# A change to a kernel

A Trainium2 kernel in raw Bass. Each change is traced through the code before it is run; then its result is given, and at the end why.

## The inputs

From the reference program:

~~~python
D_MODEL = 1024
BATCH = 1
SEQ = 256
DEPTH = 2
HEAD_DIM = 64
H_SB = 4
H_FOX = 4
H_MLA = 4
H_DIL = 4
N_HEADS_OUT = H_SB + H_FOX + H_MLA + H_DIL
D_MIX = N_HEADS_OUT * HEAD_DIM
Q_BLOCK = 128
ROPE_THETA = 10000.0
MLA_Q_LORA = 256
MLA_KV_LORA = 128
MLA_NOPE = 64
MLA_ROPE = 32
MLA_V = HEAD_DIM
DIL_BRANCHES = ((128, 1), (512, 4), (2048, 16))
N_BR = len(DIL_BRANCHES)
N_SB = 3 * H_SB * HEAD_DIM
N_FOX = 3 * H_FOX * HEAD_DIM + H_FOX
N_MLA = MLA_Q_LORA + MLA_KV_LORA + MLA_ROPE
N_DIL = 3 * N_BR * H_DIL * HEAD_DIM
N_IN = N_SB + N_FOX + N_MLA + N_DIL
N_GROUPS = 4
EXPERTS_PER_GROUP = 4
N_EXPERTS = N_GROUPS * EXPERTS_PER_GROUP
TOP_K = 2
D_EXPERT = 512
MOE_BLOCK = 256
LN_EPS = 1e-5
RMS_EPS = 1e-6
D_FF = ((8 * D_MODEL // 3 + 127) // 128) * 128
FFN_HALF = 0.5
N_SUB = 3
ML_HEADS = 4
ML_QK = D_MODEL // 2
ML_V = D_MODEL
ML_DK = ML_QK // ML_HEADS
ML_DV = ML_V // ML_HEADS
ML_CHUNK = 64
ML_IN = 2 * ML_QK + 2 * ML_V + 2 * ML_HEADS
MB_EXPAND = 2
MB_GROUPS = 4
def setup_inputs(seed=0):
    out = dict(first_inputs(seed))
    for name, value in second_inputs(seed + 1).items():
        if name != "x":
            out[name + "_2"] = value
    return out
def setup_inputs(seed=0):
    import zlib
    import numpy as np
    out = dict(_drawn_inputs(seed))
    spreads = {}
    factors = {'b_forget': 3.361,
     'g_cq': 7.152,
     'g_ckv': 5.346,
     'g_head': 4.293,
     'b_group': 8.0,
     'b_expert': 8.0,
     'mb_conv_b_2': 8.0,
     'mb_D_2': 3.714}
    for name, (base, spread) in spreads.items():
        noise = np.random.default_rng([zlib.crc32(name.encode()), seed]).standard_normal(out[name].shape)
        drawn = base * np.exp(spread * noise) if base else spread * noise
        out[name] = __import__('jax').numpy.asarray(drawn.astype(out[name].dtype))
    for name, factor in factors.items():
        out[name] = (out[name] * factor).astype(out[name].dtype)
    return out
~~~

## The kernel

This version passes the check below. Parts that the changes do not touch are left out, as marked.

~~~python
from contextlib import ExitStack, contextmanager
import math
import numpy as np
import concourse.bass as bass
from concourse import mybir
F32 = mybir.dt.float32
F32R = mybir.dt.float32r
ALU = mybir.AluOpType
ACT = mybir.ActivationFunctionType
AX = mybir.AxisListType.X
P = 128
RAW = 3
SPLIT = 2
PIECE = 2048
NEG = -1e30
LOG1P_SERIES_BELOW = 0.03
class Tally:
    def __init__(self):
        self.count, self.around = 0, []
    def at(self, more=0, times=1, per=1):
        value = times * ((self.count + more) // per)
# ... lines 22 to 24 left out
    def add(self, n=1):
        self.count += n
TALLIES = ("raw", "piece", "proj", "tr_act", "tr_dve", "turn", "row", "y", "mlp", "pe_step",
           "act_step", "dve_step", "head", "group", "gathered", "block", "even", "odd", "fixed", "chunk", "ada", "over", "root", "stick")
class Tallies:
    def __init__(self):
        self.raw, self.piece, self.proj = Tally(), Tally(), Tally()
# ... lines 32 to 36 left out
        self.pe_step, self.act_step, self.dve_step = Tally(), Tally(), Tally()
        self.all = (self.raw, self.piece, self.proj, self.tr_act, self.tr_dve, self.turn, self.row,
                    self.y, self.mlp, self.pe_step, self.act_step, self.dve_step, self.head, self.group,
# ... lines 40 to 46 left out
    def add(self, **more):
        for name, n in more.items():
            self.all[TALLIES.index(name)].add(n)
    @contextmanager
    def loop(self, engine, n, per):
        before = self.counts()
# ... lines 53 to 147 left out
def build(nc, A, out):
    S, D = A["x"].shape[1:]
    L = A["w_in"].shape[0]
    NT = S // P
    KD = D // P
    E, FE = A["w1"].shape[1], A["w1"].shape[3]
# ... lines 154 to 164 left out
    with ctx:
# ... lines 166 to 193 left out
        K4 = 4 * KD * S
        XTh = at("XTh", [P, KD, S], F32R, wide_at)
        XTl = at("XTl", [P, KD, S], F32R, wide_at + K4)
        OTh = at("OTh", [P, KD, S], F32R, feat_at)
        OTl = at("OTl", [P, KD, S], F32R, feat_at + K4)
        OT = [at(f"OT{part}", [P, KD, S], F32R, proj_at + 4 * part * (N_IN + 4)) for part in range(2)]
        MTh = at("MTh", [P, 2 * KD, S], F32R, feat_at)
        MTl = at("MTl", [P, 2 * KD, S], F32R, proj_at)
# ... lines 202 to 218 left out
        Xh = at("Xh", [P, NT, KD, P], F32R, feat_at + 4 * 4096)
        Xl = at("Xl", [P, NT, KD, P], F32R, Y_at)
# ... lines 221 to 234 left out
        c_wide = mid_all[:, 0:KD * 63].rearrange("p (k n) -> p k n", n=63)
# ... lines 236 to 238 left out
        rows = sb("rows", [P, L, D])
# ... lines 240 to 245 left out
        wr_h = ctx.enter_context(nc.sbuf_tensor("wr_h", [P, L, KD, 20], F32R))
        wr_l = ctx.enter_context(nc.sbuf_tensor("wr_l", [P, L, KD, 20], F32R))
# ... lines 248 to 254 left out
        g_cq, g_ckv, g_head = const("g_cq", L, 2), const("g_ckv", L), const("g_head", L, KD)
        ml_norm, mb_norm = const("ml_norm", KD), const("mb_norm", 16)
        conv_w, conv_b = const("conv_w", 4, 24), const("conv_b", 24)
        mb_head, D_skip = const("mb_head", 2, 32), const("D_skip", 16)
        c_feat = sb("c_feat", [P, KD])
# ... lines 260 to 274 left out
        w_router = temp[:, 0:L * KD * 20].rearrange("p (l k n) -> p l k n", l=L, k=KD)
# ... lines 276 to 283 left out
        raw_used = sem("raw_used")
# ... lines 285 to 316 left out
        ada_added = sem("ada_added")
# ... lines 318 to 418 left out
        N_BLOCKS = E + N_OVER
        TAKEN = [(0, 0), (0, 1)]
        for f in range(E - 1):
            TAKEN += [(f + 1, 0), (f + 1, 1), (f, 2)]
        TAKEN += [(E - 1, 2)]
# ... lines 424 to 439 left out
        def split_scalar(act, t, n=PIECE, raw_ahead=0):
# ... lines 441 to 446 left out
        def split_vector(dve, t, n=PIECE, raw_ahead=0):
# ... lines 448 to 467 left out
        def products_ready(eng, t, more=1):
            eng.wait_ge(piece_done, t.piece.at(more + SPLIT))
        KH = KD // 2
# ... lines 471 to 489 left out
        def project_tensor(pe, t, lhs, widths, depth=2, arrived=None, behind=None, narrow=None, single={}, between=None,
                           by_tile=None):
            first = t.piece.count
            for j, n in enumerate(widths):
# ... lines 494 to 497 left out
                for k in range(0 if j in single or (j == 0 and by_tile) else depth):
# ... lines 499 to 516 left out
                if j in single:
                    split_arrived(pe, t)
                    single[j](parts(t, n), 2 * (j % 2)).then_inc(piece_done, 1)
                    t.add(raw=1, piece=1)
                t.add(proj=1)
                if behind:
                    behind(j)
# ... lines 524 to 526 left out
        def project_move(eng, t, split, tt, widths, take, depth=2, behind=None, more=0,
                         single={}, beyond=()):
            first = t.piece.count
            def split_next():
                if not sizes:
                    return
                if t.piece.count + t.ahead - first in beyond:
                    t.add(raw=1)
                    if split is split_vector:
                        eng.wait_ge(raw_used, t.raw.at(RAW + t.ahead))
                split(eng, t, sizes.pop(0))
            sizes = [single.get(j, KH * n) for j, n in enumerate(widths) for _ in range(1 if j in single else depth)]
            sizes = (sizes + [PIECE] * more)[t.ahead:]
            depths = [1 if j in single else depth for j in range(len(widths))]
            for j, n in enumerate(widths):
                depth = depths[j]
                for k in range(depth):
                    split_next()
                    if k == depth - 1:
                        eng.wait_ge(piece_done, t.piece.at(1 + SPLIT + k))
                        take(j, ps[:, 2 * (j % 2) + tt, 0:n]).then_inc(proj_act if tt == 0 else proj_dve, 1)
                for k in range(depth):
                    used(t)
                t.add(proj=1)
                if behind:
                    behind(j)
# ... lines 553 to 670 left out
        def rsqrt_scalar(act, t, n):
# ... lines 672 to 675 left out
            t.add(act_step=1)
# ... lines 677 to 684 left out
        def softplus_vector(dve, t, n):
            u, e, l, s, m, o = (small[:, i, 0:n] for i in (0, 1, 2, 3, 4, 5))
            nc.vector.scalar_tensor_tensor(s, u, -1.0, u, ALU.mult, ALU.max).then_inc(dve_did, 1)
            t.add(dve_step=1, act_step=1)
            dve.wait_ge(act_did, t.act_step.at())
# ... lines 690 to 703 left out
        def softplus_scalar(act, t, n):
# ... lines 705 to 708 left out
            t.add(dve_step=1, act_step=1)
# ... lines 710 to 832 left out
        def mlp_up_tensor(pe, t, n, between=None):
            pieces, blocks = n // 256, n // P
            for m in range(2):
# ... lines 836 to 839 left out
                for i in range(pieces):
                    split_arrived(pe, t)
                    wh, wl = parts(t, n)
                    for f in range(blocks):
                        to = ps[:, 2 * m + f // 2, (f % 2) * S:(f % 2 + 1) * S]
                        columns = slice(f * P, (f + 1) * P)
                        for b in range(KD // pieces):
                            k = i * (KD // pieces) + b
                            last = product(to, (wh[:, b, columns], wl[:, b, columns]), (XTh[:, k, :], XTl[:, k, :]),
                                           start=(i == 0 and b == 0 and f % 2 == 0),
                                           stop=(i == pieces - 1 and b == KD // pieces - 1 and f % 2 == 1))
# ... lines 851 to 925 left out
            nc.vector.tensor_tensor(extra_l[k][:, :], ring[:, j, :], extra_h[k][:, :].bitcast(F32),
                                    ALU.subtract).then_inc(raw_used, 1)
# ... lines 928 to 939 stand in the diff
            by_row = w.rearrange("p k (i h n) -> p k h i n", h=2, n=512)
            for i in range(first, last):
                g, k = i // KD, i % KD
                if g < 4:
                    load_piece(sp, t, by_row[:, k, g % 2, 4 * (g // 2):4 * (g // 2) + 4, :])
                else:
                    load_piece(sp, t, w[:, 2 * k:2 * k + 2, 8 * D:9 * D])
        def ada_tensor(pe, t, first, last):
            for i in range(first, last):
                g, k = i // KD, i % KD
                part = sum(end < i for end in ADA_ENDS)
                opens, closes = i == ADA_STARTS[part], i == ADA_ENDS[part]
                if opens and ADA_BANKS[part] == 7:
# ... lines 953 to 955 left out
                for q in range(4):
# ... lines 957 to 959 left out
                    else:
                        j, m, feature = 1 + q % 2, 2, 2 * k + q // 2
                        start, stop = feature == 0, feature == KD - 1
                    at_column = 31 - ada_row(j, m) % 32
                    done_ = nc.tensor.matmul(ps[32 * j:32 * j + 32, ADA_BANKS[part], :], c_wide[:, feature, at_column:at_column + 32],
                                             piece[:, q, :], start=start, stop=stop)
                done_.then_inc(raw_used, 1)
# ... lines 967 to 969 left out
        def ada_vector(dve, t, l, part, ring_from=0):
            g = ADA_STARTS[part] // KD
            if part == 0:
                dve.wait_ge(raw_used, t.raw.at(RAW + 1))
            else:
                dve.wait_ge(raw_used, t.raw.at(RAW + RING.index(ADA_ENDS[part]) + 1 - ring_from))
            parts_ = [(slice(0, P), g % 2)] if g < 4 else [(slice(32, 64), 0), (slice(64, 96), 1)]
            for where, h in parts_:
                to = rows[where, l, h * 512:(h + 1) * 512]
                last = nc.vector.tensor_tensor(to, to, ps[where, ADA_BANKS[part], :], ALU.add)
            last.then_inc(ada_added, 1)
            t.add(ada=1)
# ... lines 982 to 992 left out
        def stage_scalar(act, t, first=False):
# ... lines 994 to 997 left out
            split_scalar(act, t)
            silu_scalar(act, t, 512)
            for _ in range(5):
                split_scalar(act, t)
# ... lines 1002 to 1004 left out
        def stage_vector(dve, t, first=False):
# ... lines 1006 to 1009 left out
            for _ in range(3):
                split_vector(dve, t)
            h_vector(dve, t, 512, 4)
            for _ in range(3):
                split_vector(dve, t)
# ... lines 1015 to 1039 left out
        def mlp_scalar(act, t, n):
            extra_scalar(act, t, 0, 0)
            split_scalar(act, t, raw_ahead=1)
            silu_scalar(act, t, 512)
            for _ in range(2):
                split_scalar(act, t, raw_ahead=1)
# ... lines 1046 to 1053 left out
            split_scalar(act, t, raw_ahead=1)
# ... lines 1055 to 1060 left out
        def mlp_vector(dve, t, n):
            extra_vector(dve, t, 0, 0, 1)
            split_vector(dve, t, raw_ahead=1)
            split_vector(dve, t, raw_ahead=1)
            h_vector(dve, t, 512, 3)
            split_vector(dve, t, raw_ahead=1)
# ... lines 1067 to 1074 left out
            split_vector(dve, t, raw_ahead=1)
# ... lines 1076 to 1079 left out
            for _ in range(3):
                used(t)
            t.add(mlp=1, raw=2)
# ... lines 1083 to 1092 stand in the diff
                    f, part = TAKEN[u - 4]
                    if part == 0:
                        sp.wait_ge(first_half_used, t.fixed.at(f + 1))
                    elif part == 1:
# ... lines 1097 to 1099 left out
                for m in range(2):
                    if k < 2:
                        w = A[("w1", "w3")[m]][l, e].rearrange("(p j) n -> p j n", j=KD)[:, 4 * k:4 * k + 4, :]
# ... lines 1103 to 1107 left out
            t.add(fixed=E)
# ... lines 1109 to 1151 left out
        def over_pool(pool, l):
# ... lines 1153 to 1159 left out
            for tt in range(NT):
                last = nc.gpsimd.tensor_tensor(Xl[:, tt, :, :], X[:, tt, :].rearrange("p (f j) -> p j f", j=KD),
# ... lines 1162 to 1167 left out
            for o in range(N_OVER):
                for c in range(6):
# ... lines 1170 to 1176 left out
                    pool.indirect_dma_start(over_w[n % 3], None, table,
                                            bass.IndirectOffsetOnAxis(ap=over_row[:, 4 * o + r:4 * o + r + 1], axis=0),
                                            bounds_check=L * E * 256 - 1, oob_is_err=False).then_inc(over_ready[n % 3], 16)
# ... lines 1180 to 1199 left out
        def expert_tensor(pe, t):
            for g, of in enumerate(GROUPS):
# ... lines 1202 to 1206 left out
                for j in range(KD):
# ... lines 1208 to 1220 left out
            def up(f, a):
                u = TAKEN.index((f, a))
# ... lines 1223 to 1225 left out
                for j in range(4 * a, 4 * a + 4):
                    for hf in range(2):
                        c = (j % 4) * 512 + hf * 256
                        last = nc.tensor.matmul(ps[64 * hf:64 * hf + 64, f % 2, :], columns[:, j, :],
                                                w[:, :, c:c + 256], start=(j == 0), stop=(j == KD - 1))
# ... lines 1231 to 1238 left out
            def down(f):
                u = TAKEN.index((f, 2))
# ... lines 1241 to 1253 left out
            def over_up(o, c):
# ... lines 1255 to 1258 left out
                for j in range(4 * a, 4 * a + 4):
                    for hf in range(2):
                        at_ = (j % 4) * 512 + hf * 256
                        last = nc.tensor.matmul(ps[64 * hf:64 * hf + 64, 2 + m, 0:256], columns[:, j, :],
                                                over_w[n % 3][:, at_:at_ + 256], start=(j == 0), stop=(j == KD - 1))
# ... lines 1264 to 1289 left out
            for f in range(E):
                o = f // 2
                shared, opens = o < N_OVER, f % 2 == 0
                if f + 1 < E:
# ... lines 1294 to 1296 left out
                if f + 1 < E:
# ... lines 1298 to 1307 left out
                if f + 1 < E:
# ... lines 1309 to 1311 left out
            t.add(block=N_BLOCKS, even=8, odd=8, fixed=E, chunk=6 * N_OVER, over=N_OVER)
            pe.wait_ge(y_moved, t.fixed.at())
            pe.wait_ge(over_y_moved, t.over.at())
        def expert_scalar(act, t):
# ... lines 1316 to 1340 left out
            def over_store(o):
# ... lines 1342 to 1346 left out
                r = 64 * (E + o)
# ... lines 1348 to 1351 left out
            for f in range(E):
# ... lines 1353 to 1355 left out
                if f + 1 < E:
# ... lines 1357 to 1360 left out
            t.add(block=N_BLOCKS, even=8, odd=8, fixed=E, chunk=6 * N_OVER, over=N_OVER)
            split_ahead(act, t, split_scalar)
        def expert_vector(dve, t, l, first, second):
# ... lines 1364 to 1378 left out
                    dve.wait_ge(gather_to_dve, t.gathered.at(4 * g + i + 1))
                    nc.vector.tensor_copy(XG[GROUPS[g]][:, 2 * i + 1, 0:n], ps[:, 3, 0:n]).then_inc(gather_dve, 1)
            choose_slots(0)
# ... lines 1382 to 1388 stand in the diff
            t.add(group=3, gathered=12)
            nc.vector.tensor_scalar(Y[:, :, :], X[:, :, :], ALPHA, None, ALU.mult)
            def hidden(f):
# ... lines 1392 to 1401 left out
            for f in range(E):
# ... lines 1403 to 1407 left out
                if f + 1 < E:
# ... lines 1409 to 1414 left out
                if f + 1 < E:
                    turned_hidden(f + 1)
            t.add(block=N_BLOCKS, even=8, odd=8, fixed=E, chunk=6 * N_OVER, over=N_OVER)
            split_ahead(dve, t, split_vector)
# ... lines 1419 to 1448 left out
        W_IN = [512, 512, 512, 420, 512, 512, 384, 512, 512, 384, 384]
        W_AT = [0, DIL, DIL + 512, FOX + 768, DIL + 1024, 512, None, None, 1024, DIL + 1536, DIL + 1920]
        UQ, UKV = 6, 7
# ... lines 1452 to 1454 left out
        def attention_sync(sp, t, l):
            w, of_latents = A["w_in"][l], {UQ: A["w_uq"][l], UKV: A["w_ukv"][l]}
            unit = 0
            for j, n in enumerate(W_IN):
# ... lines 1459 to 1462 left out
                for piece in pieces:
                    if unit - 2 in ADA_UNITS:
                        i = ADA_UNITS.index(unit - 2)
                        ada_sync(sp, t, l, i, i + 1)
                    load_piece(sp, t, blocks_of(piece))
                    unit += 1
                t.add(proj=1)
# ... lines 1470 to 1476 stand in the diff
                else:
                    ada_sync(sp, t, l, x, x + 1)
# ... lines 1479 to 1499 left out
        def take_in(tt):
            move = nc.scalar.copy if tt == 0 else nc.vector.tensor_copy
            def take(j, src):
                if j in (UQ, UKV):
                    return move((q_mla if j == UQ else kv)[:, tt, :], src)
                return move(proj[:, tt, W_AT[j]:W_AT[j] + W_IN[j]], src)
            return take
        def attention_prepare_tensor(pe, t):
# ... lines 1508 to 1536 left out
            def behind(j):
# ... lines 1538 to 1556 left out
                elif j == UQ:
# ... lines 1558 to 1560 left out
                elif j == UKV:
# ... lines 1562 to 1569 left out
            def between(u):
                if u in ADA_UNITS:
                    i = ADA_UNITS.index(u)
# ... lines 1573 to 1576 left out
            project_tensor(pe, t, x_lhs, W_IN, by_tile=first_x_tile_arrived, behind=behind, between=between,
                           single={UQ: of_latents(0, 2), UKV: of_latents(2, 1)})
# ... lines 1579 to 1583 left out
        def attention_prepare_scalar(act, t, l):
            def behind(j):
                if j == 3:
# ... lines 1587 to 1594 left out
                    t.add(act_step=1, dve_step=2)
# ... lines 1596 to 1599 left out
                if j == 5:
                    t.add(dve_step=3, root=1)
                    turn_scalar(act, t, latent_blocks(l)[1])
                    t.add(pe_step=1)
# ... lines 1604 to 1610 left out
                    transposed_move_scalar(act, t, input_blocks(4, 8)[1])
                    transposed_move_scalar(act, t, mla_blocks()[1])
            turned_x_scalar(act, t, 0, X_BANKS)
# ... lines 1614 to 1620 stand in the diff
            t.add(pe_step=1, act_step=2, dve_step=5, stick=8)
        def rotate(dve, x1, x2, cos, sin, shape, at=(temp[:, 768:1536], temp[:, 1536:2304])):
            n = int(np.prod(shape[1:]))
# ... lines 1624 to 1639 left out
        def attention_prepare_vector(dve, t, l):
# ... lines 1641 to 1648 left out
            def forget_steps():
# ... lines 1650 to 1660 left out
                t.add(dve_step=2, act_step=1)
# ... lines 1662 to 1679 left out
            def forget_rows():
                dve.wait_ge(pe_did, t.pe_step.at(1))
                t.add(pe_step=1)
# ... lines 1683 to 1714 left out
            def behind(j):
# ... lines 1716 to 1730 left out
                if j == 5:
                    ada_vector(dve, t, l, 0)
# ... lines 1733 to 1735 left out
                elif j == UQ:
                    stick_z(0)
                    stick_z(1)
                elif j == UKV:
# ... lines 1740 to 1745 left out
                elif j == 9:
                    transposed_move_vector(dve, t, input_blocks(4, 8)[1])
                    transposed_move_vector(dve, t, mla_blocks()[1])
                    dve.wait_ge(act_did, t.act_step.at(1))
                    STT(sb_sp, sb_z, 0.0, sb_sp, ALU.max, ALU.add).then_inc(dve_did, 1)
                    t.add(dve_step=1)
            if l == 0:
                turned_x_vector(dve, t, 0, 0, X_BANKS)
                turned_x_vector(dve, t, 0, 1, X_BANKS)
# ... lines 1755 to 1761 stand in the diff
                last = TT(sb_z[:, h, :], sb_z[:, h, :], ps[:, 6 + h % 2, 0:384], ALU.subtract)
                last.then_inc(stick_read, 1)
            dve.drain().then_inc(dve_did, 1)
            t.add(dve_step=1, act_step=2, stick=8)
# ... lines 1766 to 1770 left out
        def stick_tensor(pe, t):
            pe.wait_ge(act_did, t.act_step.at(4))
# ... lines 1773 to 1777 left out
            t.add(pe_step=2, act_step=4, dve_step=11, stick=8)
        def stick_vector(dve, t):
            dve.wait_ge(pe_did, t.pe_step.at(1))
            nc.vector.tensor_copy(heads_out[:, :, 0:4, :],
                                  ps[:, 6, :].rearrange("p (h t d) -> p t h d", h=4, t=NT)).then_inc(dve_did, 1)
            t.add(pe_step=1, dve_step=1)
# ... lines 1784 to 1813 left out
        def ada_in_ring(pe, t, i):
            n = RING.index(i)
            t.add(raw=n)
            pe.wait_ge(raw_used, t.raw.at(RAW))
            ada_tensor(pe, t, i, i + 1)
            t.add(raw=-n - 1)
        def out_split_scalar(act, t, unit):
            split_scalar(act, t, raw_ahead=RING.index(OUT_UNITS[unit]) - t.ahead)
        def out_split_vector(dve, t, unit):
            n = RING.index(OUT_UNITS[unit])
            dve.wait_ge(raw_used, t.raw.at(RAW + n))
            split_vector(dve, t, raw_ahead=n - t.ahead)
        def turned_out(part, b):
            return OT[part][:, b, :]
# ... lines 1828 to 1860 left out
        def softmax_heads_tensor(pe, t):
# ... lines 1862 to 1895 left out
            turn(0)
            for i in range(NH):
                if i % 2 == 0 and i + 4 < NH:
# ... lines 1899 to 1905 stand in the diff
                if i in TURN_AT:
                    pe.wait_ge(dve_did, t.dve_step.at(1))
                    turn_out_tensor(pe, t, TURN_AT.index(i))
            t.add(head=NH)
        def softmax_heads_scalar(act, t, l):
# ... lines 1911 to 1924 left out
            for i in range(NH):
                if i + 1 < NH:
                    exponentials(i + 1)
                if i == NH - 2:
# ... lines 1929 to 1934 stand in the diff
                                         ACT.Square).then_inc(act_did, 1)
                if i in TURN_AT:
                    turn_out_scalar(act, t, TURN_AT.index(i), l)
            t.add(head=NH)
        def softmax_heads_vector(dve, t, l):
# ... lines 1940 to 1970 left out
            def mix_others():
                dve.wait_ge(act_did, t.act_step.at(2))
# ... lines 1973 to 1995 left out
            for i in range(NH):
                if i + 2 < NH:
                    mask(i + 2)
                if i == 0:
# ... lines 2000 to 2009 stand in the diff
                if i == WEIGH_AT:
                    head_roots_vector(dve, t, early, 0, 24)
# ... lines 2012 to 2015 left out
                if i in TURN_AT:
                    turn_out_vector(dve, t, TURN_AT.index(i), l)
            t.add(head=NH)
        def attention_finish_tensor(pe, t, l):
            def unit(n):
                j, k = OUT_UNITS[n]
                pe.wait_ge(raw_used, t.raw.at(RAW + RING.index(OUT_UNITS[n]) + 1))
# ... lines 2023 to 2032 left out
            pe.wait_ge(turned_lo, t.turn.at(1))
            unit(0)
# ... lines 2035 to 2041 stand in the diff
            pe.wait_ge(ada_added, t.ada.at(1))
            t.add(proj=2, act_step=3, dve_step=4, root=2)
        def attention_finish_scalar(act, t, l):
            act.wait_ge(dve_did, t.dve_step.at(3))
            nc.scalar.activation(late_sq, late.rearrange("p t h d -> p t (h d)"), ACT.Square).then_inc(act_did, 1)
            out_split_scalar(act, t, 2)
            turn_out_scalar(act, t, 3, l)
            out_split_scalar(act, t, 3)
# ... lines 2050 to 2053 left out
            t.add(raw=len(RING), piece=4, proj=2, act_step=3, dve_step=4, ada=6, root=2)
        def attention_finish_vector(dve, t, l):
            dve.wait_ge(act_did, t.act_step.at(3))
            head_means_vector(dve, late_sq, 24, 8)
# ... lines 2058 to 2064 stand in the diff
                dve.wait_ge(piece_done, t.piece.at(3 + j + SPLIT))
                nc.vector.scalar_tensor_tensor(Y[:, 1, s], X[:, 1, s], ALPHA, ps[:, 2 * j + 1, :], ALU.mult,
                                               ALU.add).then_inc(proj_dve, 1)
# ... lines 2068 to 2070 left out
            t.add(raw=len(RING), piece=4, proj=2, act_step=3, dve_step=4)
            projected(dve, t)
            nc.vector.scalar_tensor_tensor(Y[:, 0, :], X[:, 0, :], ALPHA, Y[:, 0, :], ALU.mult, ALU.add)
# ... lines 2074 to 2080 stand in the diff
                last = product(ps[0:20, 0, 0:S], (wr_h[:, 0, b, :], wr_l[:, 0, b, :]), (XTh[:, b, :], XTl[:, b, :]),
                               start=(b == 0), stop=(b == KD - 1))
            last.then_inc(pe_did, 1)
            pe.wait_ge(dve_did, t.dve_step.at(1))
            pe.wait_ge(ada_added, t.ada.at(1))
            for tt in range(NT):
# ... lines 2087 to 2095 stand in the diff
            for st in range(NT):
                nc.tensor.matmul(ps[:, 2, 16:32], cum[:, st, P:S], one_hot(st), start=(st == 0), stop=(st == NT - 1))
# ... lines 2098 to 2104 stand in the diff
            g = small[:, 1, 0:8]
            act.wait_ge(dve_did, t.dve_step.at(2))
            nc.scalar.activation(g, g, ACT.Exp).then_inc(act_did, 1)
            d = small[:, 2, 0:2]
            act.wait_ge(dve_did, t.dve_step.at(4))
            nc.scalar.activation(d, d, ACT.Exp).then_inc(act_did, 1)
# ... lines 2111 to 2117 stand in the diff
            gexp, d = view(1, 4), view(2, 1)
            top, first, second = view(3, 1), view(4, 1), view(5, 1)
            group = view(6, 4)
# ... lines 2121 to 2134 left out
            dve.wait_ge(pe_did, t.pe_step.at(1))
            nc.vector.tensor_copy(rowT[0:20, 1, :], ps[0:20, 0, 0:S]).then_inc(dve_did, 1)
            dve.wait_ge(pe_did, t.pe_step.at(2))
# ... lines 2138 to 2144 left out
            dve.wait_ge(act_did, t.act_step.at(1))
# ... lines 2146 to 2164 left out
            dve.wait_ge(act_did, t.act_step.at(2))
# ... lines 2166 to 2172 left out
            dve.wait_ge(pe_did, t.pe_step.at(3))
# ... lines 2174 to 2213 left out
            t.add(pe_step=3, act_step=2, dve_step=4)
# ... lines 2215 to 2249 left out
        def first_layer_tensor(pe, t, l):
            attention_prepare_tensor(pe, t)
            softmax_heads_tensor(pe, t)
# ... lines 2253 to 2259 stand in the diff
            layer_norm_tensor(pe, t, l, LN2G, 2)
        def first_layer_scalar(act, t, l):
            attention_prepare_scalar(act, t, l)
# ... lines 2263 to 2287 left out
        def half_squares_scalar(act, n, tt, h):
            act.wait_ge(half_summed, 4 * FFNS.index(n) + 2 * tt + h + 1)
# ... lines 2290 to 2299 left out
        def norm_pool(pool, what, n, tt):
            at, of = (0 if what == "y" else 2) + tt, NORMS.index((what, n, tt)) + 1
# ... lines 2302 to 2304 left out
        def norm_arrived(dve, what, n, tt):
            dve.wait_ge(norm_ready, NORMS.index((what, n, tt)) + 1)
# ... lines 2307 to 2362 left out
        def mixer_end_scalar(act, t, n, added):
# ... lines 2364 to 2366 left out
            split_scalar(act, t)
            act.wait_ge(x_new, 2 * n + 1)
            squares_scalar(act, X, 0, 2)
            split_scalar(act, t)
# ... lines 2371 to 2378 left out
        def mixer_end_vector(dve, t, n):
# ... lines 2380 to 2383 left out
            split_vector(dve, t)
# ... lines 2385 to 2388 left out
            split_vector(dve, t)
# ... lines 2390 to 2394 left out
        def ffn_end_scalar(act, t, n):
            more = n + 1 < len(SECOND)
            if more:
                split_scalar(act, t)
            half_squares_scalar(act, n, 0, 0)
            half_squares_scalar(act, n, 0, 1)
            if more:
                act.wait_ge(x_new, 2 * n + 1)
                squares_scalar(act, X, 0, 2)
                split_scalar(act, t)
            half_squares_scalar(act, n, 1, 0)
            half_squares_scalar(act, n, 1, 1)
            if more:
# ... lines 2408 to 2411 left out
        def gated_half_vector(dve, n, tt, h):
            if h == 0:
                dve.wait_ge(half_squared, 2 * FFNS.index(n) + tt + 1)
            else:
                dve.wait_ge(squared, NORMS.index(("y", n, tt)) + 1)
            columns = slice(512 * h, 512 * (h + 1))
            nc.vector.tensor_tensor(carried[:, tt, columns], ps[:, 4 + 2 * tt + h, :], post[:, columns], ALU.mult)
        def ffn_end_vector(dve, t, n):
            more = n + 1 < len(SECOND)
            if more:
                split_vector(dve, t)
# ... lines 2423 to 2426 left out
            if more:
# ... lines 2428 to 2430 left out
                split_vector(dve, t)
            gated_half_vector(dve, n, 1, 0)
            gated_half_vector(dve, n, 1, 1)
            if more:
                turned_x_vector(dve, t, 0, 0, Y_BANKS)
            added_vector(dve, n, 1)
            if more:
# ... lines 2438 to 2475 left out
        def mlstm_tensor(pe, t):
# ... lines 2477 to 2484 left out
            def moved(more=1):
                pe.wait_ge(proj_act, t.proj.at(more))
                pe.wait_ge(proj_dve, t.proj.at(more))
# ... lines 2488 to 2585 left out
            def o_turn(part):
                if part:
                    pe.wait_ge(o_turned_out, 2)
                for i in range(2):
                    for tt in range(NT):
                        last = nc.tensor.transpose(ps[:, 5, i * S + tt * P:i * S + (tt + 1) * P],
                                                   columns(6)(2 * part + i, tt), ident[:, :])
                last.then_inc(o_turned, 1)
            def behind(j):
# ... lines 2595 to 2607 left out
            project_tensor(pe, t, x_lhs, ML_X, by_tile=x_tile_arrived, behind=behind, narrow=ML_G)
# ... lines 2609 to 2635 left out
            t.add(pe_step=3, dve_step=5, act_step=2)
# ... lines 2637 to 2643 left out
        def mlstm_scalar(act, t):
# ... lines 2645 to 2649 left out
            def behind(j):
# ... lines 2651 to 2658 left out
            def split_next():
                split_scalar(act, t)
# ... lines 2661 to 2686 left out
            project_move(act, t, split_scalar, 0, ML_X, take, behind=behind, more=2)
# ... lines 2688 to 2701 left out
            for part in range(2):
                sigmoid(2 * part, 2 + part)
# ... lines 2704 to 2711 left out
            for part in range(2):
                act.wait_ge(o_turned, 2 + part)
                sigmoid(4 + 2 * part, 5)
                act.wait_ge(o_sig, 3 + part)
# ... lines 2716 to 2722 left out
            t.add(pe_step=3, dve_step=4, act_step=1)
        def mlstm_vector(dve, t):
            TT, TS, STT = nc.vector.tensor_tensor, nc.vector.tensor_scalar, nc.vector.scalar_tensor_tensor
            def gate_steps():
                dve.wait_ge(pe_did, t.pe_step.at(1))
# ... lines 2728 to 2736 left out
            def gate_differences():
                dve.wait_ge(pe_did, t.pe_step.at(2))
# ... lines 2739 to 2742 left out
            def running_maxima():
                dve.wait_ge(pe_did, t.pe_step.at(3))
# ... lines 2745 to 2751 left out
            def behind(j):
# ... lines 2753 to 2767 left out
            def split_next():
                split_vector(dve, t)
# ... lines 2770 to 2795 left out
            def roots_of_heads():
                dve.drain()
                STT(ml_den, ml_den, -1.0, ml_den, ALU.mult, ALU.max)
                dve.wait_ge(act_did, t.act_step.at())
# ... lines 2800 to 2832 left out
            project_move(dve, t, split_vector, 1, ML_X, take, behind=behind, more=2)
            t.first = t.piece.count
            t.add(pe_step=3, dve_step=3)
# ... lines 2836 to 2850 left out
            t.add(dve_step=1, act_step=1)
# ... lines 2852 to 2897 left out
        pair_at = lambda name: 4 + 2 * (PAIRS.index(name) % 2)
# ... lines 2899 to 2903 left out
        def side_free(pe, name):
            if SIDE.index(name):
                pe.wait_ge(side_used, SIDE.index(name))
        def pair_free(pe, name):
            v = PAIRS.index(name)
            if v >= 2:
                pe.wait_ge(pair_used[v % 2], v // 2)
        def pair_done(instruction, name):
            instruction.then_inc(pair_used[PAIRS.index(name) % 2], 1)
# ... lines 2913 to 2924 left out
        def mamba_tensor(pe, t):
# ... lines 2926 to 2966 left out
            def turn_z(q, part, bank):
                pe.wait_ge(proj_act, t.proj.at(z_first + 2 + q - t.proj.count))
                pe.wait_ge(proj_dve, t.proj.at(z_first + 2 + q - t.proj.count))
                for i in range(2):
                    for tt in range(NT):
                        last = nc.tensor.transpose(ps[:, bank, i * S + tt * P:i * S + (tt + 1) * P],
                                                   z_staged(q)[:, tt, (2 * part + i) * P:(2 * part + i + 1) * P],
                                                   ident[:, :])
                last.then_inc(z_turned, 1)
            def half_unit(i, tt):
# ... lines 2977 to 2979 left out
                if i < 8:
                    k, bank, lhs, first, done_ = i % 2, 0, x_lhs, i % 2 == 0, i % 2 == 1
                    if first:
                        pe.wait_ge((proj_act, proj_dve)[tt], t.proj.at(1))
                else:
                    k, bank, lhs, first, done_ = (i - 8) // 2, out_banks(i), m_lhs, True, True
# ... lines 2986 to 2993 left out
                for b in range(KH):
                    last = product(ps[:, bank + tt, :], lhs(k * KH + b, tt), (wh[:, b, :], wl[:, b, :]),
                                   start=(first and b == 0), stop=(done_ and b == KH - 1))
# ... lines 2997 to 3006 left out
            def behind(j):
# ... lines 3008 to 3017 left out
            project_tensor(pe, t, x_lhs, MB_X, by_tile=x_tile_arrived, behind=behind)
# ... lines 3019 to 3057 left out
            def square_sums(p):
                pe.wait_ge(sq_ready, p + 1)
                if p == 0:
                    pe.wait_ge(side_used, SIDE.index("xs3") + 1)
# ... lines 3062 to 3092 left out
            t.add(pe_step=1, act_step=2, dve_step=2)
        def mamba_take(eng, tt):
            move = nc.scalar.copy if tt == 0 else nc.vector.tensor_copy
            def take(j, src):
                if j == DT:
                    return move(tok32(dt_tok)[:, tt, :], src)
                u = chunk_of.index(j)
# ... lines 3100 to 3121 left out
        def mamba_scalar(act, t):
# ... lines 3123 to 3138 left out
            def behind(j):
                if j == DT:
# ... lines 3141 to 3143 left out
                    t.add(act_step=1)
                elif j > DT:
                    first_tap(j - 2)
            def split_next():
                split_scalar(act, t)
                used(t)
            def early_z(q):
                for part in range(2):
                    act.wait_ge(z_turned, 2 * q + part + 1)
                    last = nc.scalar.activation(zT[:, 4 * q + 2 * part:4 * q + 2 * part + 2, :].rearrange("p b s -> p (b s)"),
                                                ps[:, 6 + part, :], ACT.Silu)
                last.then_inc(z_moved, 1)
            project_move(act, t, split_scalar, 0, MB_X[:-1], mamba_take(act, 0), behind=behind, more=2)
            t.add(pe_step=1, dve_step=1)
# ... lines 3158 to 3194 left out
            def z_out(q, part):
                act.wait_ge(z_turned, 2 * q + part + 1)
                nc.scalar.copy(zT[:, 4 * q + 2 * part:4 * q + 2 * part + 2, :].rearrange("p b s -> p (b s)"),
# ... lines 3198 to 3222 left out
        def mamba_vector(dve, t):
# ... lines 3224 to 3238 left out
            def step_sizes():
# ... lines 3240 to 3244 left out
                t.add(act_step=1)
                dve.wait_ge(act_did, t.act_step.at())
# ... lines 3247 to 3252 left out
            def sums():
                b = pair_at("sums")
                dve.wait_ge(pe_did, t.pe_step.at(1))
                t.add(pe_step=1)
# ... lines 3257 to 3274 left out
            def behind(j):
# ... lines 3276 to 3282 left out
            def split_next():
                split_vector(dve, t)
                used(t)
            project_move(dve, t, split_vector, 1, MB_X[:-1], mamba_take(dve, 1), behind=behind, more=2)
# ... lines 3287 to 3381 left out
        def loads():
            return [
                (rope64[:, :, :], A["c_rope64"]), (rope32[:, :, :], A["c_rope32"]), (consts[:, :], A["c_small"]),
                (masks[:, :, :], A["c_masks"]), (cum[:, :, :], A["c_cum"]), (later[:, :], A["c_later"]),
                (temp[:, 0:L * KD * 20], A["c_router"]), (rows[0:4, :, :], A["c_norms"]),
# ... lines 3387 to 3391 left out
        SECOND = [(l, s) for l in range(L) for s in range(3)]
# ... lines 3393 to 3441 left out
        def _(pe):
# ... lines 3443 to 3445 left out
            t.add(dve_step=2, act_step=1)
# ... lines 3447 to 3462 left out
        def _(act):
# ... lines 3464 to 3466 left out
            act.dma_start(c_feat[:, :], A["c_2"][0].rearrange("(p j) -> p j", j=KD)).then_inc(c_loaded, 16)
# ... lines 3468 to 3474 left out
            t.add(act_step=1)
            split_scalar(act, t)
# ... lines 3477 to 3492 left out
        def _(dve):
# ... lines 3494 to 3499 left out
            t.add(dve_step=2, act_step=1)
            split_vector(dve, t)
# ... lines 3502 to 3517 left out
def kernel(**inputs):
# ... lines 3519 to 3522 left out
    A = {name: nc.dram_tensor(f"in_{name}", a.shape, F32, kind="ExternalInput").ap()
# ... lines 3524 to 3528 left out
~~~

## The check

Each version is built for the chip and then run in the instruction-level simulator with its race detector on. The run must end, and the outputs must be finite and agree with the reference within bounds. A version can fail by a data race, a semaphore race, a deadlock, NaN or inf, wrong values, a read of memory that it has not written, or a refusal by the build. The simulator fills memory that was never written with NaN and refuses most reads of bytes that still belong to an earlier tile. The race detector takes semaphore waits and drains, with what follows from them, as order. Queue order serves between TensorE's matmuls and transposes, except in the row-tile case below; on another engine it does not order a compute instruction's write after an earlier compute instruction's read, whatever the distance. It also counts as data races, when nothing orders them, two engines on one PSUM bank and 32-partition quadrant, reads included; two matmuls from different row tiles of one tiling mode into one bank and quadrant; and two Pool instructions in which different Q7 cores both read or both write the same 16 partitions, the cores being counted from each operand's start partition. A wait on an engine's compute instruction covers its earlier compute instructions. Most reads of SBUF or PSUM bytes last written under another tensor's name are refused, padding included.

## Change 1, to the kernel above

~~~diff
--- before.py
+++ after.py
@@ -928,12 +928,13 @@
         ADA_PIECES = 36
         def ada_row(j, m):
             return 32 * j + m + (19 if j == 0 else 0)
-        ADA_UNITS, ADA_IN_HEADS = range(4, 12), 28
+        ADA_UNITS = range(4, 12)
         ADA_FIRST = len(ADA_UNITS)
-        RING = [(0, 0), (1, 0)] + list(range(8, 28)) + [(0, 1), 28, (1, 1)] + list(range(29, 36))
-        ADA_ENDS, ADA_BANKS = (7, 15, 23, 28, 31, 35), (7, 7, 7, 7, 1, 5)
+        ADA_HEADS, SPLIT_HEAD = [i for i in range(20) if i % 4 < 3], 7
+        RING = [(0, 0)] + list(range(8, 14)) + [(1, 0)] + list(range(14, 23)) + [(0, 1), 23, (1, 1)] + list(range(24, 36))
+        ADA_ENDS, ADA_BANKS = (7, 15, 23, 26, 31, 35), (7, 7, 7, 1, 5, 4)
         ADA_STARTS = (0,) + tuple(i + 1 for i in ADA_ENDS[:-1])
-        BEHIND_OUTPUT = 35
+        BEHIND_OUTPUT = 27
         OUT_UNITS = [x for x in RING if isinstance(x, tuple)]
         def ada_sync(sp, t, l, first, last):
             w = A["ada_w_2"][l].rearrange("(p k) n -> p k n", k=KD)
@@ -1083,10 +1084,9 @@
         def expert_sync(sp, t, l):
             sp.wait_ge(piece_done, t.piece.at(SPLIT))
             sp.dma_start(kv_all[:, 0:512], A["c_slot"]).then_inc(slots_ready, 16)
-            for u in [2, 3, 0, 1] + list(range(4, 3 * E)):
-                if u == 3:
-                    ada_sync(sp, t, l, BEHIND_OUTPUT, BEHIND_OUTPUT + 1)
-                elif u == 0:
+            for u in [2, 0, 1, 3] + list(range(4, 3 * E)):
+                if u == 0:
+                    ada_sync(sp, t, l, BEHIND_OUTPUT, ADA_PIECES)
                     sp.wait_ge(raw_used, t.raw.at(RAW))
                 e, k = TAKEN[u]
                 if u > 3:
@@ -1382,7 +1382,9 @@
             choose_slots(1)
             over_vector(dve, t, l)
             move(0)
-            ada_vector(dve, t, l, 5, ring_from=len(RING))
+            for part in (4, 5):
+                dve.drain()
+                ada_vector(dve, t, l, part, ring_from=len(RING))
             choose_slots(2)
             move(1)
             move(2)
@@ -1470,7 +1472,7 @@
             w = A["w_out"][l]
             for x in RING:
                 if x == BEHIND_OUTPUT:
-                    continue
+                    break
                 if x in OUT_UNITS:
                     j, k = x
                     load_piece(sp, t, blocks_of(w[k * KH * P:(k + 1) * KH * P, j * 512:(j + 1) * 512]))
@@ -1614,7 +1616,7 @@
             if l == 0:
                 split_scalar(act, t)
             turned_x_scalar(act, t, 1, X_BANKS)
-            project_move(act, t, split_scalar, 0, W_IN, take_in(0), behind=behind, more=2, single={UQ: 768, UKV: 512},
+            project_move(act, t, split_scalar, 0, W_IN, take_in(0), behind=behind, more=1, single={UQ: 768, UKV: 512},
                          beyond=[u + 2 for u in ADA_UNITS])
             act.wait_ge(dve_did, t.dve_step.at(4))
             nc.scalar.activation(sb_z, sb_z, ACT.Exp).then_inc(act_did, 1)
@@ -1755,7 +1757,7 @@
                 split_vector(dve, t)
                 turned_x_vector(dve, t, 1, 0, X_BANKS)
                 turned_x_vector(dve, t, 1, 1, X_BANKS)
-            project_move(dve, t, split_vector, 1, W_IN, take_in(1), behind=behind, more=2, single={UQ: 768, UKV: 512},
+            project_move(dve, t, split_vector, 1, W_IN, take_in(1), behind=behind, more=1, single={UQ: 768, UKV: 512},
                          beyond=[u + 2 for u in ADA_UNITS])
             for h in range(4):
                 dve.wait_ge(stick_ready, t.stick.at(5 + h))
@@ -1899,7 +1901,8 @@
                     scores(i // 2 + 2)
                 if i + 1 < NH:
                     turn(i + 1)
-                ada_in_ring(pe, t, ADA_FIRST + i)
+                if i in ADA_HEADS:
+                    ada_in_ring(pe, t, ADA_FIRST + ADA_HEADS.index(i))
                 if i == 0:
                     stick_tensor(pe, t)
                 output(i)
@@ -1929,6 +1932,8 @@
                     act.wait_ge(dve_did, t.dve_step.at(2))
                     nc.scalar.activation(lse[:, 0:3, :], lse[:, 0:3, :], ACT.Exp).then_inc(act_did, 1)
                 move(i)
+                if i == SPLIT_HEAD - 1:
+                    out_split_scalar(act, t, 1)
                 if i == SQUARE_AT:
                     act.wait_ge(output_used, t.head.at(8))
                     nc.scalar.activation(early_sq, early.rearrange("p t h d -> p t (h d)"),
@@ -2000,10 +2005,11 @@
                     stick_vector(dve, t)
                 if i == NH - 1:
                     mix_others()
+                if i == SPLIT_HEAD:
+                    out_split_vector(dve, t, 1)
                 use(i)
-                done_ = ADA_FIRST + i + 1
-                if done_ % KD == 0:
-                    ada_vector(dve, t, l, done_ // KD - 1)
+                if i in ADA_HEADS and ADA_FIRST + ADA_HEADS.index(i) == ADA_ENDS[1]:
+                    ada_vector(dve, t, l, 1)
                 if i == SUM_AT:
                     dve.wait_ge(act_did, t.act_step.at(1))
                     head_means_vector(dve, early_sq, 0, 24)
@@ -2035,7 +2041,7 @@
             unit(1)
             pe.wait_ge(dve_did, t.dve_step.at(4))
             turn_out_tensor(pe, t, 3)
-            ada_in_ring(pe, t, 28)
+            ada_in_ring(pe, t, 23)
             pe.wait_ge(turned_lo, t.turn.at(2))
             unit(2)
             unit(3)
@@ -2058,7 +2064,7 @@
             head_roots_vector(dve, t, late, 24, 8)
             out_split_vector(dve, t, 2)
             turn_out_vector(dve, t, 3, l)
-            ada_vector(dve, t, l, 3)
+            ada_vector(dve, t, l, 2)
             out_split_vector(dve, t, 3)
             def take(j):
                 s = slice(j * 512, (j + 1) * 512)
@@ -2074,7 +2080,7 @@
         o_lhs = lambda b, tt: (OTh[:, b, tt * P:(tt + 1) * P], OTl[:, b, tt * P:(tt + 1) * P])
         def route_tensor(pe, t, l):
             turn_x_tensor(pe, t)
-            ada_in_ring(pe, t, 32)
+            ada_in_ring(pe, t, 27)
             pe.wait_ge(turned_lo, t.turn.at(2))
             pe.wait_ge(params_ready, t.block.at(N_BLOCKS, per=N_BLOCKS))
             for b in range(KD):
@@ -2087,9 +2093,8 @@
                 last = nc.tensor.matmul(ps[:, 1, 20 * tt:20 * tt + 20], rowT[0:20, 1, tt * P:(tt + 1) * P],
                                         ident[0:20, 0:20], start=True, stop=True)
             last.then_inc(pe_did, 1)
-            for i in (33, 34, 35):
+            for i in range(28, 32):
                 ada_in_ring(pe, t, i)
-            t.add(raw=len(RING))
             pe.wait_ge(dve_did, t.dve_step.at(3))
             one_hot = lambda st: route[:, 16 * st:16 * st + 16]
             nc.tensor.matmul(ps[:, 2, 0:16], cum[:, 0, 0:P], one_hot(0), start=True, stop=True)
@@ -2098,7 +2103,9 @@
             for st in range(NT):
                 last = nc.tensor.matmul(ps[:, 2, 32:48], ones[:, :], one_hot(st), start=(st == 0), stop=(st == NT - 1))
             last.then_inc(pe_did, 1)
-            t.add(pe_step=3, act_step=2, dve_step=4)
+            for i in range(32, ADA_PIECES):
+                ada_in_ring(pe, t, i)
+            t.add(raw=len(RING), pe_step=3, act_step=2, dve_step=4)
         def route_scalar(act, t):
             turn_x_scalar(act, t)
             nc.scalar.copy(Xh[:, :, :, :], X[:, :, :].rearrange("p t (f j) -> p t j f", j=KD)).then_inc(xh_ready, 1)
@@ -2111,7 +2118,7 @@
             t.add(pe_step=3, act_step=2, dve_step=4)
         def route_vector(dve, t, l):
             turn_x_vector(dve, t)
-            ada_vector(dve, t, l, 4, ring_from=len(RING))
+            ada_vector(dve, t, l, 3, ring_from=len(RING))
             view = lambda i, n: small[:, i, 0:NT * n].rearrange("p (t n) -> p t n", t=NT)
             lg = view(0, 20)
             glog, elog = lg[:, :, 0:4], lg[:, :, 4:20]
@@ -2253,7 +2260,7 @@
             attention_finish_tensor(pe, t, l)
             layer_norm_tensor(pe, t, l, LN1G, 1)
             pe.wait_ge(proj_dve, t.proj.at())
-            for i in (29, 30, 31):
+            for i in (24, 25, 26):
                 ada_in_ring(pe, t, i)
             route_tensor(pe, t, l)
             expert_tensor(pe, t)
~~~

### Trace

1. Hunks in order.
 - Constants: `RING`, `ADA_HEADS`, `SPLIT_HEAD = 7`, `ADA_ENDS (7,15,23,26,31,35)`, `ADA_BANKS (7,7,7,1,5,4)`, `BEHIND_OUTPUT = 27`.
 - `expert_sync`: unit order 2,0,1,3, with pieces 27..35 loaded before unit 0.
 - `expert_vector`: parts 4 and 5 are added, each behind a drain.
 - `attention_sync`: `break` at 27.
 - `project_move`: `more=1` on both engines.
 - Heads: TensorE takes ada pieces only in `ADA_HEADS`. ScalarE splits unit 1 at head 6 and VectorE at head 7. Part 1 is added in the heads.
 - Finish: piece 23 and part 2.
 - Route: 27, then 28..31, then 32..35 after the counting matmuls. VectorE adds part 3.
 - First layer: 24, 25, 26.

2. Ring arithmetic. The new order is (0,0)=0, 8..13=1..6, (1,0)=7, 14..22=8..16, (0,1)=17, 23=18, (1,1)=19, 24..35=20..31. The length is 32, and the old one is 2+20+3+7=32, so every `t.add(raw=len(RING))` keeps its size. Sync loads indices 0..22 before the break and nine more in `expert_sync`, 32 in all.

3. Does TensorE use each piece once? The old code took 8..27, one per head, so NH is 20. `ADA_HEADS` is 0,1,2,4,5,6,...,16,17,18, 15 heads, giving pieces 8..22. Then come 23 in finish, 24..26, 27, 28..31 and 32..35. All are present and in ring order.

4. Unit 1's split. With `more=2` the engines left `project_move` two pieces ahead, and with `more=1` they leave one ahead, because `split_next` returns on an empty `sizes`. `out_split_scalar(act, t, 1)` passes `raw_ahead = 7 - t.ahead`. With one ahead that names raw index 7, provided `split_scalar` counts from `t.ahead`, as the old unit 2 call relied on. Both engines use the same form, and unit 2 finds two ahead as before.

5. Can the new split deadlock? ScalarE after `move(6)` needs raw 7 loaded. With three raw slots its slot is freed by raw 4, which is piece 11 at head 4. VectorE at head 7 waits until indices below 7 are used; index 6 is piece 13 at head 6, issued before `output(6)`. TensorE at head 8 takes piece 14, index 8, after `raw_used` covers index 7. VectorE signals that before `use(7)` and after `mask(9)`, whose scores are issued at TensorE head 4. Nothing points backwards.

6. Part 1. Piece 15 is list index 7, head 9. VectorE adds it after `use(9)`, and TensorE has issued it before `output(9)`. Piece 16 opens bank 7 at head 10, after that add if the hidden opening wait does what it did at head 8. Part 2 then stays open until piece 23, as part 3 stayed open until 28 before. Heads and `turn_out` already ran beside an open bank 7.

7. Finish. VectorE splits (0,1), index 17, after piece 22, index 16, from head 18. TensorE takes 23, index 18, and VectorE adds part 2 on `RAW + 19`, then splits index 19. The chain is sequential. The following `pe.wait_ge(ada_added, t.ada.at(1))` depends on hidden tally lines in `ada_tensor`. Closed parts there fall from 4 to 3, and at the route wait from 5 to 4. A tally driven by opening or closing parts shifts equally. A fixed tally would ask for part 3's add too early, but no printed line shows one.

8. Values. Part 3 is 24..26 and part 4 is 27..31, both g=3, and both add into half 1 of `rows`. Part 5 is g=4 on partitions 32:64 and 64:96. Starts 24, 27, 32 give g=3, 3, 4. The first norm cannot have needed g=3 in full, since the old pieces 29..31 came after it. The new code still has g=0..2 added by then. The second norm comes after the experts, when all parts are in.

9. Same-engine hazards on `rows`. Part 4 re-reads half 1 written by part 3, and part 5 re-reads half 1 on partitions 64..95 written by part 4. The Trainium skill's VectorE page warns that its pipeline flush does not make a same-engine read-after-write safe. Each iteration of `for part in (4, 5)` begins with `dve.drain()`, which closes both.

10. Banks 1 and 5. Bank 1 receives 24..26 where it received 29..31. Logits enter bank 1 after the `dve_did` wait, and the signalled VectorE copy follows `ada_vector(..., 3, ...)` in queue order, so the part 3 read is covered. Bank 5 opens at the same point as before, with piece 27 in place of 32.

11. Bank 4. It opens after `pe.wait_ge(dve_did, t.dve_step.at(3))`, late in route, and after `turned_lo`. Earlier VectorE readers are therefore past. VectorE reads it in `expert_vector` after `move(0)`, behind a `raw_used` wait covering index 31. Could expert work write banks 4 or 5 before that read? Printed gathers use bank 3, ups use banks 0/1 and 2/3, and `turn` and `down` need `hidden(0)`, which VectorE makes after the adds. The gather and slot lines are partly hidden, and no printed one touches bank 4.

12. Pieces 32..35 now follow the third `pe_did`. Is `c_wide` or the raw ring overwritten meanwhile? Unit 0 waits `raw_used` at `t.raw.at(RAW)` after all nine loads, which holds ring reuse back until piece 35 is consumed. `c_wide` lies in `mid_all`, and no printed VectorE line before `move(0)` writes there. `move(0)` follows TensorE gathers queued behind piece 35.

13. Unit order. Unit 2 still precedes the ada loads. Unit 3 moves behind units 0 and 1, so its buffer is written later than before. Its semaphore lines are hidden. The tallies `even=8, odd=8` suggest expert parity, under which 2,3 and 0,1 keep their relative order. TensorE needs no expert unit before finishing route, so sync's wait for piece 35 closes no cycle.

14. Weighing. No certain fault appears. The riskiest access is part 5's accumulation in bank 4 after the last route signal, closed by the `raw_used` wait in `ada_vector` and by `turn` depending on `hidden`. Residual doubt lies in the hidden ada tally and the hidden gather banks. The forecast is that the version will pass.

Verdict before the run: it passes the check (chance of passing: 73 in 100).

### Result

The version passed the check. It also gave the right result on a Trainium2 chip.

## Why change 1 passed

A near version failed with a data race:

~~~text
RaceCondition: Single-core race (core 0)
READ(rows) without proper synchronization with prior op WRITE(rows) which is DVE instruction #380, but this READ is only synchronized with DVE instructions through #378.
Prior Instruction I-14422 : DVE TensorTensor wait:S[raw_used]>=59 out=[dt.float32@rows_set+512:[[2048, 128], [1, 512]]] in=[dt.float32@rows_set+512:[[2048, 128], [1, 512]], dt.float32@ps_set+2560:[[4096, 128], [1, 512]]] op=AluOpType.add  update:S[ada_added]++1
[cut]
~~~

From that version to this one:

~~~diff
--- before.py
+++ after.py
@@ -1384,4 +1384,5 @@
             move(0)
             for part in (4, 5):
+                dve.drain()
                 ada_vector(dve, t, l, part, ring_from=len(RING))
             choose_slots(2)
~~~

The easiest place to break is `rows` in `expert_vector`, where the change puts two additions back to back. Part 4 (pieces 27..31, g=3) adds bank 5 into half 1 of `rows` on all 128 partitions. Part 5 (pieces 32..35, g=4) then adds bank 4, and its second instruction reads half 1 again on partitions 64..95. `dve.drain()` at the head of the second trip orders that read.

The near version has no drain in the loop. Its message names the prior write I-14422, DVE #380: `rows_set+512`, 128 partitions by 512, fed from `ps_set+2560`, which is bank 5. That is part 4's add. The reader is not printed; it is likely part 5's second instruction. Part 5's wait on `raw_used` covers matmuls that never waited for #380, so the read was ordered only through #378.

The rule comes from the message and the check: queue order on VectorE does not order a read after a write. The VectorE page also refuses the pipeline flush as such an order, but it measured that one intervening op removed the staleness, and part 5's first instruction stands between. Whether the near version goes wrong on a chip is not run.

In the kernel before the change, part 4 was added in `route_vector` and part 5 in `expert_vector`, with waits such as `dve.wait_ge(act_did, t.act_step.at(2))` between them.

The trace in hindsight. Step 9 decided it: it named part 5's re-read of half 1 on partitions 64..95 after part 4's write and closed it with the drain. The message shows only the part 4 write unordered, so the first trip's drain is not shown to be needed. Step 14 ranked bank 4 as riskiest, while the near run failed on `rows`. Steps 4, 6, 7, 11, 12 and 13 leaned on left-out lines: the split counts, the bank 7 opening wait, the `ada` tally, the gather lines, the loader's tally and the semaphores of the expert units. The pass settles these doubts for the check, and the right result on the chip agrees.

To carry over. When a change places two read-modify-write additions into one SBUF tensor next to each other on VectorE, compare their partitions and columns, and look for a drain or a wait that covers the first write itself. A wait on the matmuls that feed the second addition does not cover it if those matmuls never waited for that write.
